# A change to a kernel

A Trainium2 kernel in Tile. Each change is traced through the code before it is run; then its result is given, and at the end why.

## The inputs

From the reference program:

~~~python
D_MODEL = 1024
BATCH = 1
SEQ = 512
DEPTH = 2
N_MIXERS = 2
N_HEADS = 16
HEAD_DIM = D_MODEL // N_HEADS
Q_BLOCK = 128
CONV_WIDTH = 3
D_FF = 4 * D_MODEL
PLE_DIM = 256
N_ATTN = (DEPTH + 1) // 2
N_CONV = DEPTH // 2
RMS_EPS = 1e-6
NEG_INF = -1e30
kernel_name = "fox_shortconv_hybrid_trunk"
_drawn_inputs = setup_inputs
def setup_inputs(seed: int = 0) -> dict:
    key = jax.random.key(seed)
    ks = jax.random.split(key, 14)
    f32 = jnp.float32
    nrm = lambda k, shape, scale: jax.random.normal(k, shape, f32) * scale
    x = jax.random.normal(ks[0], (BATCH, SEQ, D_MODEL), f32)
    p = jax.random.normal(ks[1], (DEPTH, BATCH, SEQ, PLE_DIM), f32)
    norm_g = 1.0 + nrm(ks[2], (DEPTH, 6, D_MODEL), 0.05)
    w_attn_in = nrm(ks[3], (N_ATTN, D_MODEL, 3 * D_MODEL + N_HEADS), D_MODEL ** -0.5)
    b_forget = 2.0 + nrm(ks[4], (N_ATTN, N_HEADS), 0.5)
    w_attn_out = nrm(ks[5], (N_ATTN, D_MODEL, D_MODEL), D_MODEL ** -0.5)
    w_conv_in = nrm(ks[6], (N_CONV, D_MODEL, 3 * D_MODEL), D_MODEL ** -0.5)
    conv_w = nrm(ks[7], (N_CONV, CONV_WIDTH, D_MODEL), CONV_WIDTH ** -0.5)
    w_conv_out = nrm(ks[8], (N_CONV, D_MODEL, D_MODEL), D_MODEL ** -0.5)
    w_mlp_up = nrm(ks[9], (DEPTH, D_MODEL, D_FF), D_MODEL ** -0.5)
    w_mlp_down = nrm(ks[10], (DEPTH, D_FF, D_MODEL), D_FF ** -0.5)
    w_ple_proj = nrm(ks[11], (DEPTH, PLE_DIM, D_MODEL), PLE_DIM ** -0.5)
    w_ple_gate = nrm(ks[12], (DEPTH, D_MODEL, D_MODEL), D_MODEL ** -0.5)
    return {"x": x, "p": p, "norm_g": norm_g, "w_attn_in": w_attn_in,
            "b_forget": b_forget, "w_attn_out": w_attn_out, "w_conv_in": w_conv_in,
            "conv_w": conv_w, "w_conv_out": w_conv_out, "w_mlp_up": w_mlp_up,
            "w_mlp_down": w_mlp_down, "w_ple_proj": w_ple_proj, "w_ple_gate": w_ple_gate}
def setup_inputs(seed=0):
    import zlib
    import numpy as np
    out = dict(_drawn_inputs(seed))
    spreads = {}
    factors = {}
    for name, (base, spread) in spreads.items():
        noise = np.random.default_rng([zlib.crc32(name.encode()), seed]).standard_normal(out[name].shape)
        drawn = base * np.exp(spread * noise) if base else spread * noise
        out[name] = __import__('jax').numpy.asarray(drawn.astype(out[name].dtype))
    for name, factor in factors.items():
        out[name] = (out[name] * factor).astype(out[name].dtype)
    return out
~~~

## The kernel

This version passes the check below.

~~~python
from contextlib import ExitStack
import concourse.bass as bass
import concourse.tile as tile
from concourse import mybir
from concourse._compat import with_exitstack
from concourse.masks import make_identity
F32 = mybir.dt.float32
F32R = mybir.dt.float32r
AF = mybir.ActivationFunctionType
ALU = mybir.AluOpType
PSUM = bass.MemoryType.PSUM
DRAM = bass.MemoryType.DRAM
P = 128
D = 1024
S = 512
H = 16
HD = 64
FF = 4096
KT = D // P
NB = S // P
EPS = 1e-6
NEG = -1e30
PUT_OFF = 46000
LAG = 2
AHEAD = 2
STACK = 6
PAGES = 70
RAWS = 14
LEAD = 1
V_CHUNKS = ((768, 272), (0, 512), (512, 256))
SOON = 8
O_SOON = 1
FEW = 4
BLOCKS = ((0, 0), (1, 0), (0, 1), (1, 1), (2, 1), (3, 1), (2, 0), (3, 0))
EARLY = 4
BY_HAND = 2
SCORED = 12
LEFT = 10
LATE = 0
WARM = 16
PLE_OFF = 34000
PRODUCTS = {
    1: ("A11", "B11"), 2: ("A12", "B21"), 3: ("S4", "B22"), 4: ("A22", "T4"),
    5: ("S1", "T1"), 6: ("S2", "T2"), 7: ("S3", "T3"),
}
STEPS = (1, 2, 4, 5, 6, 7, 3)
class Pair:
    def __init__(self, hi, lo):
        self.hi, self.lo = hi, lo
    def at(self, view):
        return Pair(view(self.hi), view(self.lo))
@with_exitstack
def trunk(ctx: ExitStack, tc, g4T, x, xT, pT, g, g0T, wv, wqk, bf, wo, wci, cw, wco, wup, wdn, wpp, wpg, out):
    nc = tc.nc
    pool = lambda name, bufs, **k: ctx.enter_context(tc.tile_pool(name=name, bufs=bufs, **k))
    consts = pool("consts", 1)
    raws = pool("raws", RAWS)
    normed = pool("normed", 1)
    pages = pool("pages", PAGES)
    small = pool("small", 8)
    psum = pool("psum", 8, space=PSUM)
    dram = pool("dram", 1, space=DRAM)
    def page(name, dtype=F32):
        return pages.tile([P, S], dtype, tag="pg", name=name)
    def bank(name):
        return psum.tile([P, S], F32, tag="ps", name=name)
    def stat(name, n=1, dtype=F32):
        return small.tile([P, n], dtype, tag=f"st{n}", name=name, bufs=32 if n == 1 else 8)
    ident = consts.tile([P, P], F32, tag="ident", name="ident")
    make_identity(nc, ident)
    junk = consts.tile([P, S], F32, tag="junk", name="junk")
    neg_half = consts.tile([P, 1], F32, tag="neg_half", name="neg_half")
    nc.gpsimd.memset(neg_half, -0.5)
    g4_cols = []
    loads, order, where, ready, fetched, begun = [], [], {}, {}, [], [0]
    derived = {}
    def plan(key, src):
        where[key] = len(order)
        order.append((key, len(loads)))
        loads.append(src)
    def plan_down(l, gr):
        at = {}
        for name, r, c in (("B11", 0, 0), ("B21", 1, 0), ("B12", 0, 1), ("B22", 1, 1)):
            for p in range(2):
                at[name, p] = len(loads)
                loads.append(wdn[l, c, 4 * gr + 2 * p + r])
        for i in STEPS:
            name = PRODUCTS[i][1]
            for p in range(2):
                where["dn", l, gr, name, p] = len(order)
                order.append((("dn", l, gr, name, p), at if name[0] == "T" else at[name, p]))
        derived[l, gr] = at
    def fetch(upto):
        while len(fetched) < min(upto, len(loads)):
            n = len(fetched)
            raw = raws.tile([P, S], F32, tag="raw", name=f"raw{n}")
            fetched.append(raw)
            src = loads[n]
            nc.sync.dma_start(raw[:, : src.shape[-1]], src)
    def derive(l, gr):
        at = derived.pop((l, gr))
        fetch(max(at.values()) + 1)
        B = {key: fetched[n][:, :S] for key, n in at.items()}
        for p in range(2):
            for name, a, b in (("T1", "B12", "B11"), ("T3", "B22", "B12"), ("T2", "B22", "T1"),
                               ("T4", "B21", "T2")):
                t = page(f"{name}_{l}_{gr}_{p}")
                derived[l, gr, name, p] = t
                B[name, p] = t[:, :S]
                nc.gpsimd.tensor_tensor(out=B[name, p], in0=B[a, p], in1=B[b, p], op=ALU.subtract)
    def prepare(upto):
        while begun[0] < min(upto, len(order)):
            n = begun[0]
            begun[0] += 1
            key, at = order[n]
            if key[0] == "dn" and key[1:3] in derived:
                derive(*key[1:3])
            hi, lo = page(f"wh{n}", F32R), page(f"wl{n}", F32R)
            if isinstance(at, dict):
                raw, eng, w = derived.pop(key[1:]), nc.gpsimd, S
            else:
                fetch(at + 1)
                raw, eng, w = fetched[at], nc.vector, loads[at].shape[-1]
                fetched[at] = None
            if key[0] == "pg":
                c = g4_cols[key[1]][:, key[3] : key[3] + 1]
                nc.scalar.mul(hi[:, :w], raw[:, :w], c)
                nc.vector.scalar_tensor_tensor(
                    out=lo[:, :w], in0=raw[:, :w], scalar=c, in1=hi[:, :w].bitcast(F32),
                    op0=ALU.mult, op1=ALU.subtract,
                )
            else:
                split(hi[:, :w], lo[:, :w], raw[:, :w], eng)
            ready[key] = Pair(hi[:, :w], lo[:, :w])
    def wide(*key, soon=SOON):
        prepare(where[key] + 1 + soon)
        return ready[key]
    def narrow(*key, k, c, soon=SOON):
        c += k % 2 * 256
        return wide(*key, k // 2, soon=soon).at(lambda u: u[:, c : c + P])
    for l in range(2):
        if l == 0:
            for c, (_, width) in enumerate(V_CHUNKS):
                for k in range(KT * width // 512 if width < 272 else KT):
                    plan(("v", c, k), wv[c][k])
            for i in range(KT):
                for j in range(4):
                    plan(("qk", i, j), wqk[i, j])
            for k in range(KT):
                for n in range(2):
                    plan(("o", n, k), wo[n, k])
        else:
            for i in range(0, KT, 2):
                for s, key in enumerate((("cu", i), ("b", i), ("cu", i + 1))):
                    for j in range(4):
                        plan((*key, j), wci[3 * (i // 2) + s, j])
            for n in range(2):
                for k in range(KT):
                    plan(("co", n, k), wco[n, k])
        for gr in range(8):
            for i in range(2):
                for j in range(4):
                    plan(("up", l, 2 * gr + i, j), wup[l, 2 * gr + i, j])
            if gr < 7:
                plan_down(l, gr)
                continue
            for n in range(2):
                for f in range(4):
                    plan(("dn", l, gr, n, f), wdn[l, n, 4 * gr + f])
        for k in range(2):
            plan(("p", l, k), pT[l, :, k, :])
        for n in range(2):
            for k in range(2):
                plan(("pp", l, n, k), wpp[l, n, k])
        for n in range(2):
            for k in range(KT):
                plan(("pg", l, n, k), wpg[l, n, k])
    streamed, later = [0], []
    def put_off(key, work, columns=PUT_OFF):
        later.append((streamed[0] + columns, key, work))
    def due():
        while later and later[0][0] <= streamed[0]:
            later.pop(0)[2]()
    def need(*keys):
        while any(k in keys for _, k, _ in later):
            later.pop(0)[2]()
    def mm3(ps, a, b, start, stop):
        nc.tensor.matmul(ps, a.hi, b.hi, start=start, stop=False)
        nc.tensor.matmul(ps, a.hi, b.lo, start=False, stop=False)
        nc.tensor.matmul(ps, a.lo, b.hi, start=False, stop=stop)
        streamed[0] += 3 * ps.shape[-1]
        due()
    def split(hi, lo, src, eng=nc.vector):
        nc.scalar.copy(hi, src)
        eng.tensor_tensor(out=lo, in0=src, in1=hi.bitcast(F32), op=ALU.subtract)
    def split_by(hi, lo, src, by):
        nc.scalar.mul(hi, src, by)
        nc.vector.scalar_tensor_tensor(
            out=lo, in0=src, scalar=by, in1=hi.bitcast(F32), op0=ALU.mult, op1=ALU.subtract
        )
    def gain(l, i):
        ts = [page(f"g{l}_{i}_{n}") for n in range(2)]
        for n in range(2):
            nc.sync.dma_start(
                ts[n][:, :S],
                g[6 * l + i : 6 * l + i + 1, n * S : (n + 1) * S].partition_broadcast(P),
            )
        return ts
    def rstd(parts, name):
        v, y = stat(f"{name}_v"), stat(f"{name}_y")
        nc.gpsimd.tensor_scalar(
            out=v, in0=parts[0], scalar1=parts[1], scalar2=EPS, op0=ALU.add, op1=ALU.add
        )
        nc.gpsimd.tensor_tensor(out=y, in0=v, in1=neg_half, op=ALU.pow)
        return y
    def squares(src, name):
        ss = stat(name)
        nc.scalar.activation(junk, src, AF.Square, scale=D**-0.5, accum_out=ss)
        return ss
    def stats(t, xs, name):
        return rstd([squares(xs[n][:, :S], f"{name}_q{n}_{t}") for n in range(2)], f"{name}_r{t}")
    def scaled(t, n, xs, r, gB, name):
        h = page(f"{name}_h{t}_{n}")
        nc.vector.scalar_tensor_tensor(
            out=h[:, :S], in0=xs[n][:, :S], scalar=r, in1=gB[n][:, :S],
            op0=ALU.mult, op1=ALU.mult,
        )
        return h
    def turned(t, n, h, name):
        ps = bank(f"{name}_p{t}_{n}")
        for j in range(4):
            nc.tensor.transpose(ps[:, j * P : (j + 1) * P], h[:, j * P : (j + 1) * P], ident)
        return ps
    def keep(t, n, ps, hT):
        to = lambda h: h[:, 4 * n : 4 * n + 4, t * P : (t + 1) * P]
        split(to(hT.hi), to(hT.lo), ps.rearrange("p (j c) -> p j c", j=4))
    def pre_norm(t, xs, gB, hT, name):
        r = stats(t, xs, name)
        hs = [scaled(t, n, xs, r, gB, name) for n in range(2)]
        def turn():
            for n in range(2):
                keep(t, n, turned(t, n, hs[n], name), hT)
        put_off(t, turn)
    def turn_block(t, xs, hT, name, columns):
        def turn():
            for n in range(2):
                keep(t, n, turned(t, n, xs[n], name), hT)
        put_off(t, turn, columns)
    turned_x = Pair(
        *(normed.tile([P, KT, S], F32R, tag=f"hT{s}", name=f"hT{s}") for s in "hl")
    )
    def gained(m, gB, n, name, out=None):
        mg = page(name) if out is None else out
        nc.vector.tensor_tensor(out=mg[:, :S], in0=m, in1=gB[n][:, :S], op=ALU.mult)
        return mg
    def residual(t, mg, sums, xs, name):
        r = rstd(sums, f"{name}_r{t}")
        for n in range(2):
            nc.vector.scalar_tensor_tensor(
                out=xs[n][:, :S], in0=mg[n][:, :S], scalar=r, in1=xs[n][:, :S],
                op0=ALU.mult, op1=ALU.add,
            )
    def load_x(name, t):
        xs = [page(f"{name}{t}_{n}") for n in range(2)]
        for n in range(2):
            nc.sync.dma_start(xs[n][:, :S], x[t * P : (t + 1) * P, n * S : (n + 1) * S])
        return xs
    def tokens_of(pair, t):
        return pair.at(lambda h: h[:, t * P : (t + 1) * P])
    def tokens(pair, k, t):
        return pair.at(lambda h: h[:, k, t * P : (t + 1) * P])
    def soon(t, n):
        return FEW if n else SOON
    def mixer_out(kind, lhs, xs, gB, then, opened):
        mgs, sums = {}, {}
        for t, n in BLOCKS:
            if (t, n) == (2, 0):
                prepare(where[kind, 1, KT - 1] + 1 + SOON)
            at = (t, n) in opened
            ps = opened.pop((t, n)) if at else bank(f"{kind}{n}_{t}")
            for k in range(KT - 1 if at else 0, KT):
                mm3(ps, lhs(k, t), wide(kind, n, k, soon=soon(t, n)), k == 0, k == KT - 1)
            sums[t, n] = squares(ps, f"{kind}s{n}_{t}")
            mgs[t, n] = gained(ps, gB, n, f"{kind}m{n}_{t}")
            if (t, 1 - n) in mgs:
                residual(t, *([d.pop((t, i)) for i in range(2)] for d in (mgs, sums)), xs[t],
                         f"{kind}r")
                then(t)
    def attention(hT, first_xT, g0_col, first_x, by_hand):
        b_f = consts.tile([P, H], F32, tag="bf", name="b_f")
        vs = [[page(f"v{t}_{i}", F32R) for i in range(4)] for t in range(NB)]
        n_f = NB * H
        logit = stat("logit", n_f)
        lf = Pair(stat("lf_h", n_f, F32R), stat("lf_l", n_f, F32R))
        neg_c = dram.tile([NB, H, S], F32, tag="neg_c", name="neg_c")
        def logs():
            e, u, lg = stat("f_e", n_f), stat("f_u", n_f), stat("f_l", n_f)
            neg = stat("f_n", n_f)
            nc.vector.tensor_scalar(out=neg, in0=logit, scalar1=-1.0, scalar2=None, op0=ALU.mult)
            nc.vector.tensor_tensor(out=neg, in0=logit, in1=neg, op=ALU.min)
            nc.scalar.activation(e, neg, AF.Exp)
            nc.vector.tensor_scalar(out=u, in0=e, scalar1=1.0, scalar2=None, op0=ALU.add)
            nc.scalar.activation(lg, u, AF.Ln)
            rest, ru = stat("f_r", n_f), stat("f_ru", n_f)
            nc.vector.scalar_tensor_tensor(
                out=rest, in0=u, scalar=-1.0, in1=e, op0=ALU.add, op1=ALU.subtract
            )
            nc.vector.reciprocal(ru, u)
            nc.vector.tensor_tensor(out=rest, in0=rest, in1=ru, op=ALU.mult)
            nc.vector.tensor_tensor(out=lg, in0=lg, in1=rest, op=ALU.subtract)
            logf = stat("logf", n_f)
            nc.vector.scalar_tensor_tensor(
                out=logf, in0=logit, scalar=0.0, in1=lg, op0=ALU.min, op1=ALU.subtract
            )
            split(lf.hi, lf.lo, logf)
        def sums_of_logs(tri):
            ps_c = bank("ps_c")
            for b in range(NB):
                for half in (lf.hi, lf.lo):
                    nc.tensor.matmul(
                        ps_c[:H, b * P :], half[:, b * H : (b + 1) * H], tri[:, : S - b * P],
                        start=b == 0 and half is lf.hi, stop=b == NB - 1 and half is lf.lo,
                    )
            c_T = page("c_T")
            nc.vector.tensor_copy(c_T[:H, :S], ps_c[:H, :])
            for b in range(NB):
                n = (b + 1) * P
                t = page(f"neg_c{b}")
                nc.vector.tensor_scalar(
                    out=t[:H, :n], in0=c_T[:H, :n], scalar1=c_T[:H, b * P : b * P + 1],
                    scalar2=-1.0, op0=ALU.subtract, op1=ALU.mult,
                )
                nc.sync.dma_start(neg_c[b, :, :n], t[:H, :n])
        def keep_v(c, t, ps):
            c0, width = V_CHUNKS[c]
            n_v = min(width, D - c0)
            if n_v < width:
                nc.vector.scalar_tensor_tensor(
                    out=logit[:, t * H : (t + 1) * H], in0=ps[:, n_v:width], scalar=r0[t],
                    in1=b_f, op0=ALU.mult, op1=ALU.add,
                )
            for c1 in range(0, n_v, 256):
                src = ps[:, c1 : c1 + 256].rearrange("p (h d) -> p h d", d=HD)
                block = vs[t][(c0 + c1) // 256].rearrange("p (h r) -> p h r", r=P)
                split_by(block[:, :, :HD], block[:, :, HD:], src, r0[t])
        def values(c, t):
            ps = bank(f"v{c}_{t}")
            for k in range(KT):
                w = wide("v", c, k // 2).at(lambda u: u[:, k % 2 * 256 : k % 2 * 256 + 256])
                mm3(ps[:, :256], tokens(hT, k, t), w, k == 0, k == KT - 1)
            keep_v(c, t, ps)
        stacked, probs, outs, both = {}, {}, {}, {}
        def project(i):
            own = slice(0, HD), slice(HD, P)
            q = [page(f"q{e}_{i}", F32R) for e in range(2)]
            keys = [Pair(page(f"kh{e}_{i}", F32R), page(f"kl{e}_{i}", F32R)) for e in range(2)]
            for e in range(2):
                nc.gpsimd.memset(keys[e].lo[own[1 - e], :S].bitcast(F32), 0.0)
            for s in (1, 0):
                ps = bank(f"qk{i}_{s}")
                for k in range(KT):
                    mm3(
                        ps, narrow("qk", i, k=k, c=s * P),
                        hT.at(lambda h: h[:, k, :]), k == 0, k == KT - 1,
                    )
                    if k < KT - 1:
                        yield
                scaled_ps = page(f"qk{i}_{s}")[:, :S]
                nc.vector.tensor_tensor(out=scaled_ps, in0=ps, in1=r_row[:, :S], op=ALU.mult)
                ps = scaled_ps
                if s == 0:
                    for e in range(2):
                        hi, lo = q[e][own[e], :S], q[e][own[1 - e], :S]
                        nc.scalar.mul(hi, ps[own[e], :], HD**-0.5)
                        nc.vector.scalar_tensor_tensor(
                            out=lo, in0=ps[own[e], :], scalar=HD**-0.5, in1=hi.bitcast(F32),
                            op0=ALU.mult, op1=ALU.subtract,
                        )
                else:
                    for e in range(2):
                        split(keys[e].hi[own[e], :S], keys[e].lo[own[e], :S], ps[own[e], :])
                    for e in range(2):
                        nc.scalar.copy(keys[e].hi[own[1 - e], :S], ps[own[e], :])
                yield
            stacked[i] = q, keys
        def bias(h):
            i, e = h // 2, h % 2
            if e == 0:
                both[i] = page(f"pr{i}")
            long, rest = page(f"prl{h}"), page(f"prr{h}")
            probs[h] = [
                rest[:, 384:512], both[i][:, 256 * e : 256 * e + 256], rest[:, :384], long[:, :S],
            ]
            for b, pr in enumerate(probs[h]):
                n = (b + 1) * P
                nc.sync.dma_start(pr, neg_c[b, h : h + 1, :n].partition_broadcast(P))
                nc.gpsimd.affine_select(
                    out=pr[:, b * P : n], in_=pr[:, b * P : n], compare_op=ALU.is_ge,
                    fill=NEG, base=0, pattern=[[-1, P]], channel_multiplier=1,
                )
        def scores(i, b):
            n = (b + 1) * P
            nm = max(n, 256)
            heads = [(2 * i + e, bank(f"sc{2 * i + e}_{b}")) for e in range(2)]
            for (h, ps), at, key in zip(heads, *stacked[i]):
                for s, to in enumerate((key.hi, key.lo)):
                    nc.tensor.matmul(
                        ps[:, :nm], at[:, b * P : n], to[:, :nm], start=s == 0, stop=s == 1
                    )
            for h, ps in heads:
                pr = probs[h][b]
                nmx, sm, rs = (stat(f"{s}{h}_{b}") for s in ("nmx", "sm", "rs"))
                nc.vector.tensor_tensor_reduce(
                    out=pr, in0=ps[:, :n], in1=pr, scale=-1.0, scalar=3e38, op0=ALU.add,
                    op1=ALU.min, accum_out=nmx,
                )
                nc.scalar.activation(pr, pr, AF.Exp, bias=nmx, scale=-1.0, accum_out=sm)
                nc.vector.reciprocal(rs, sm)
                nc.gpsimd.tensor_scalar(out=pr, in0=pr, scalar1=rs, scalar2=None, op0=ALU.mult)
        weights, mixed = {}, {}
        def turn(h, j):
            ps = bank(f"pT{h}_{j}")
            for b in range(j, NB):
                nc.tensor.transpose(
                    ps[:, b * P : (b + 1) * P], probs[h][b][:, j * P : (j + 1) * P], ident
                )
            lo_q = min(j * P, S - 256)
            ph, pl = page(f"ph{h}_{j}", F32R), page(f"pl{h}_{j}", F32R)
            if lo_q < j * P:
                for z in (ph, pl):
                    nc.gpsimd.memset(z[:, lo_q : j * P].bitcast(F32), 0.0)
            split(ph[:, j * P : S], pl[:, j * P : S], ps[:, j * P :])
            weights[h, j] = (ph, pl)
        def mix(h, j):
            e = h % 2
            if j == 0:
                mixed[h] = bank(f"ps_o{h}")
                if e == 0:
                    outs[h // 2] = page(f"oT{h // 2}")
            ps_o = mixed[h]
            lo_q = min(j * P, S - 256)
            v = vs[j][h // 4][:, h % 4 * P : (h % 4 + 1) * P]
            ph, pl = weights.pop((h, j))
            nc.tensor.matmul(ps_o[:, lo_q:], v, ph[:, lo_q:S], start=j == 0, stop=False)
            nc.tensor.matmul(ps_o[:, lo_q:], v, pl[:, lo_q:S], start=False, stop=j == NB - 1)
            if j == NB - 1:
                a, b = slice(64 * e, 64 * e + 64), slice(64 - 64 * e, 128 - 64 * e)
                o2 = page(f"o2{h}")
                nc.scalar.copy(o2[a, :S], ps_o[b, :])
                nc.vector.tensor_tensor(
                    out=outs[h // 2][a, :S], in0=ps_o[a, :], in1=o2[a, :S], op=ALU.add
                )
                if e == 1:
                    complete.append(h // 2)
                    split_o()
        banks_o = {}
        oT, complete, streaming = [], [], [True]
        def split_o():
            if streaming:
                return
            if not oT:
                oT.append(turned_x)
            while complete:
                k = complete.pop(0)
                split(oT[0].hi[:, k, :], oT[0].lo[:, k, :], outs.pop(k)[:, :S])
        def out_part(ts, ks):
            streaming.clear()
            split_o()
            for k in ks:
                for t in ts:
                    for n in range(2):
                        if (t, n) not in banks_o:
                            banks_o[t, n] = bank(f"o{n}_{t}")
                        w = wide("o", n, k, soon=O_SOON)
                        mm3(banks_o[t, n], tokens(oT[0], k, t), w, k == 0, False)
                        yield
        def stream():
            for i in range(1, KT):
                yield from project(i)
            yield from out_part((0,), range(6))
            yield from out_part((1,), range(6))
            prepare(where["o", 1, KT - 1] + 1)
            yield from out_part((0, 1), (6,))
        nc.sync.dma_start(b_f, bf[0:1, :].partition_broadcast(P))
        E = mybir.EngineType
        r0 = {}
        r_row, every = page("r_row"), page("every")
        nc.gpsimd.memset(every[:, :P], 1.0)
        def chunk(c, after):
            width = V_CHUNKS[c][1]
            banks = [bank(f"v{c}_{t}") for t in range(NB)]
            for k in range(KT):
                if c == 0:
                    split_by(hT.hi[:, k, :], hT.lo[:, k, :], first_xT[k][:, :S], g0_col[:, k : k + 1])
                w = wide("v", c, k, soon=0)
                for t in range(NB):
                    mm3(banks[t][:, :width], tokens(hT, k, t), w, k == 0, k == KT - 1)
                after(k)
            return banks
        with tc.manual_schedule(engines={E.PE, E.DVE, E.Activation}):
            banks = {0: chunk(0, lambda k: None)}
            def between(k):
                t = k - 1
                if 0 <= t < NB:
                    r0[t] = stats(t, first_x[t], "n0")
                    nc.gpsimd.tensor_scalar(
                        out=every[:, (t + 1) * P : (t + 2) * P] if t < NB - 1 else diag[:, :P],
                        in0=ident, scalar1=r0[t], scalar2=None, op0=ALU.mult,
                    )
                if k >= NB:
                    keep_v(0, k - NB, banks[0][k - NB])
                    prepare(where["v", 2, 0] + 1 + k - NB)
            diag = page("diag")
            banks[1] = chunk(1, between)
            prepare(where["qk", 0, 0] + 2)
            spread = bank("r_row")
            for t in range(NB):
                nc.tensor.matmul(
                    spread[:, t * P : (t + 1) * P], every[:, :P],
                    every[:, (t + 1) * P : (t + 2) * P] if t < NB - 1 else diag[:, :P],
                    start=True, stop=True,
                )
            for t in range(NB):
                keep_v(1, t, banks[1][t])
            nc.scalar.copy(r_row[:, :S], spread)
        tri = page("tri", F32R)
        ones = page("ones")
        nc.gpsimd.memset(ones[:, :S], 1.0)
        nc.gpsimd.affine_select(
            out=ones[:, :S], in_=ones[:, :S], compare_op=ALU.is_ge, fill=0.0, base=0,
            pattern=[[1, S]], channel_multiplier=-1,
        )
        nc.vector.tensor_copy(tri[:, :S], ones[:, :S])
        logs()
        for t in range(NB):
            values(2, t)
            if t == 1:
                sums_of_logs(tri)
        bias(0)
        bias(1)
        for _ in project(0):
            pass
        main = stream()
        for _ in range(8):
            next(main)
        n_sc, done = 4 * H, 8
        for c in range(-SCORED, n_sc + LAG):
            if c == n_sc - BY_HAND:
                by_hand.enter_context(tc.manual_schedule(engines={E.PE}))
            last = n_sc - SCORED - 8
            share = (
                2 * (c + SCORED + 1) if c < last
                else 112 + (c - last + 1) * (28 - LEFT) // (SCORED + 7 + LAG)
            )
            while done < max(share + AHEAD, min(share + STACK, 112)):
                next(main, None)
                done += 1
            if 0 <= c < n_sc:
                turn(c // 4, c % 4)
            if c >= LAG:
                mix((c - LAG) // 4, (c - LAG) % 4)
            if c % 2 == 0 and c + SCORED < n_sc:
                scores((c + SCORED) // 8, (c + SCORED) % 8 // 2)
            for h in range(2, H):
                if c == 8 * (h // 2) - SCORED - (7 if h % 2 == 0 else 4):
                    bias(h)
        for _ in main:
            pass
        return oT[0], banks_o
    def conv(hT):
        taps = consts.tile([P, KT, 3], F32, tag="taps", name="taps")
        nc.sync.dma_start(taps, cw)
        ys = []
        def project(key, s, name, lo, hi):
            need(*range(lo // P, hi // P))
            ps = bank(name)
            for k in range(KT):
                mm3(
                    ps[:, : hi - lo], narrow(*key, k=k, c=s * P),
                    hT.at(lambda h: h[:, k, lo:hi]), k == 0, k == KT - 1,
                )
            return ps
        def gates(i, z, lo, hi):
            n = hi - lo
            c = project(("cu", i), 0, f"c{i}_{lo}", lo, hi)
            u = project(("cu", i), 1, f"u{i}_{lo}", lo, hi)
            cs = page(f"cs{i}_{lo}")
            nc.scalar.copy(cs[:, :n], c[:, :n])
            nc.vector.tensor_tensor(
                out=z[:, lo:hi], in0=u[:, :n], in1=cs[:, :n], op=ALU.mult
            )
        def finish(i, z, y, lo, hi):
            n = hi - lo
            b = project(("b", i - i % 2), i % 2, f"b{i}_{lo}", lo, hi)
            a = page(f"za{i}_{lo}")
            nc.scalar.mul(a[:, :n], z[:, lo:hi], taps[:, i, 2:3])
            for w in (1, 0):
                c = max(2 - w - lo, 0)
                nc.vector.scalar_tensor_tensor(
                    out=a[:, c:n], in0=z[:, lo + c + w - 2 : hi + w - 2],
                    scalar=taps[:, i, w : w + 1], in1=a[:, c:n], op0=ALU.mult, op1=ALU.add,
                )
            nc.vector.tensor_tensor(out=a[:, :n], in0=b[:, :n], in1=a[:, :n], op=ALU.mult)
            split(y.hi[:, lo:hi], y.lo[:, lo:hi], a[:, :n])
        for i0 in range(0, KT, 2):
            zs, both = [], []
            for i in (i0, i0 + 1):
                zs.append(page(f"z{i}"))
                both.append(Pair(page(f"yh{i}", F32R), page(f"yl{i}", F32R)))
            for lo, hi in ((0, 256), (256, 512)) if i0 == 0 else ((0, 512),):
                gates(i0, zs[0], lo, hi)
                finish(i0, zs[0], both[0], lo, hi)
                gates(i0 + 1, zs[1], lo, hi)
                need(*range(NB))
                finish(i0 + 1, zs[1], both[1], lo, hi)
            ys += both
        return lambda k, t: tokens_of(ys[k], t)
    def mlp(l, hT, xs, then, late):
        acc = {}
        def square(out, r):
            nc.scalar.activation(out, r, AF.Square)
        def up(gr, done, soon=lambda f: SOON):
            for lo, hi in ((0, 256), (256, 512)) if gr == 0 else ((0, 512),):
                n = hi - lo
                for f in range(4):
                    need(*range(lo // P, hi // P), *(range(NB) if f == 3 else ()))
                    ps = bank(f"up{l}_{gr}_{f}_{lo}")
                    for k in range(KT):
                        mm3(
                            ps[:, :n], narrow("up", l, 2 * gr + f // 2, k=k, c=f % 2 * P, soon=soon(f)),
                            hT.at(lambda h: h[:, k, lo:hi]), k == 0, k == KT - 1,
                        )
                    r = page(f"r{l}_{gr}_{f}_{lo}")
                    nc.scalar.activation(r[:, :n], ps[:, :n], AF.Relu)
                    done(f, lo, hi, r)
        def halves(gr, f, names, src, A):
            w = S // 2 * len(names)
            part = Pair(*(page(f"{names[0]}{s}{l}_{gr}_{f}", F32R) for s in "hl"))
            split(part.hi[:, :w], part.lo[:, :w], src[:, :w])
            for name, c in zip(names, (slice(0, S // 2), slice(S // 2, S))):
                A[name, f // 2] = part.at(lambda h: h[:, c])
        def quarters(gr, f, q, s, A):
            L, R = slice(0, S // 2), slice(S // 2, S)
            sums = lambda out, a, b, op: nc.gpsimd.tensor_tensor(out=out, in0=a, in1=b, op=op)
            if f % 2 == 0:
                s[f] = page(f"s34{l}_{gr}_{f}")
                sums(s[f][:, L], q[f][:, L], q[f][:, R], ALU.subtract)
                return
            left, right = q[f - 1], q[f]
            halves(gr, f, ("A12", "A22"), right, A)
            s12, s34 = page(f"s12{l}_{gr}_{f}"), s[f - 1]
            sums(s12[:, L], left[:, R], right[:, R], ALU.add)
            sums(s12[:, R], s12[:, L], left[:, L], ALU.subtract)
            sums(s34[:, R], right[:, L], s12[:, R], ALU.subtract)
            halves(gr, f, ("S1", "S2"), s12, A)
            halves(gr, f, ("S3", "S4"), s34, A)
        def down(gr, A):
            for i in STEPS:
                a_name, b_name = PRODUCTS[i]
                banks = [bank(f"dn{l}_{gr}_{i}{s}") for s in range(2)]
                for p in range(2):
                    w = wide("dn", l, gr, b_name, p)
                    for s in range(2):
                        mm3(
                            banks[s], A[a_name, p].at(lambda h: h[:, s * P : (s + 1) * P]), w,
                            p == 0, p == 1,
                        )
                for s in range(2):
                    if gr == 0:
                        acc[i, s] = page(f"acc{l}_{i}_{s}")
                        nc.scalar.copy(acc[i, s][:, :S], banks[s])
                    else:
                        a = acc[i, s][:, :S]
                        nc.vector.tensor_tensor(out=a, in0=banks[s], in1=a, op=ALU.add)
        def combine():
            for s in range(2):
                for to, i in ((2, 1), (6, 1), (7, 6), (4, 7), (6, 5), (3, 6), (5, 7)):
                    a = acc[to, s][:, :S]
                    nc.gpsimd.tensor_tensor(out=a, in0=a, in1=acc[i, s][:, :S], op=ALU.add)
            return {
                (2 * half + s, n): acc[i, s]
                for s in range(2) for i, half, n in ((2, 0, 0), (3, 0, 1), (4, 1, 0), (5, 1, 1))
            }
        for gr in range(7):
            A, s, q = {}, {}, {f: page(f"q{l}_{gr}_{f}") for f in range(4)}
            def done(f, lo, hi, r):
                square(q[f][:, lo:hi], r[:, : hi - lo])
                if lo == 0 and f % 2 == 0:
                    halves(gr, f, ("A11",), q[f], A)
                if hi == S:
                    quarters(gr, f, q, s, A)
            up(gr, done)
            down(gr, A)
        total, hs, gB = combine(), [], []
        def done(f, lo, hi, r):
            h = Pair(*(page(f"h{s}{l}_{f}", F32R) for s in "hl"))
            nc.scalar.activation(h.hi[:, :S], r[:, :S], AF.Square)
            sq = page(f"q{l}_{f}")
            square(sq[:, :S], r[:, :S])
            nc.vector.tensor_tensor(
                out=h.lo[:, :S], in0=sq[:, :S], in1=h.hi[:, :S].bitcast(F32), op=ALU.subtract
            )
            hs.append(h)
            if f == LATE:
                gB.extend(late())
        up(7, done, lambda f: SOON + 2 * f)
        for t in range(NB):
            banks = [bank(f"dn{l}_7_{t}_{n}") for n in range(2)]
            for f, n in [(f, n) for f in range(4) for n in range(2)] if t == 0 else [
                (f, n) for n in range(2) for f in range(4)
            ]:
                w = wide("dn", l, 7, n, f, soon=14)
                mm3(banks[n], tokens_of(hs[f], t), w, f == 0, f == 3)
            for n in range(2):
                a = total[t, n][:, :S]
                nc.vector.tensor_tensor(out=a, in0=banks[n], in1=a, op=ALU.add)
            fs = [total[t, n][:, :S] for n in range(2)]
            sums = [squares(f, f"fs{l}_{t}_{n}") for n, f in enumerate(fs)]
            mg = [gained(f, gB, n, None, total[t, n]) for n, f in enumerate(fs)]
            residual(t, mg, sums, xs[t], f"mr{l}")
            then(t)
    def ple(l, hT, xs, rs, gB, then):
        def proj(t, n):
            pe = bank(f"pp{l}_{n}_{t}")
            for k in range(2):
                mm3(
                    pe, tokens_of(wide("p", l, k), t),
                    wide("pp", l, n, k), k == 0, k == 1,
                )
            return pe
        early = [proj(t, n) for t, n in BLOCKS[:EARLY]]
        mgs, sums = {}, {}
        for t, n in BLOCKS:
            need(t)
            if (t, n) == (2, 0):
                prepare(where["pg", l, 1, KT - 1] + 1 + SOON)
            pe = early.pop(0) if early else None
            if pe is None and l == 1 and (t, n) == BLOCKS[-1]:
                pe = proj(t, n)
            ps = bank(f"pg{l}_{n}_{t}")
            for k in range(KT):
                w = wide("pg", l, n, k, soon=soon(t, n))
                mm3(ps, tokens(hT, k, t), w, k == 0, k == KT - 1)
            gate = page(f"gate{l}_{n}_{t}")
            nc.scalar.activation(gate[:, :S], ps, AF.Sigmoid, scale=rs[t])
            pe = pe or proj(t, n)
            e = page(f"e{l}_{n}_{t}")
            nc.vector.tensor_tensor(out=e[:, :S], in0=pe, in1=gate[:, :S], op=ALU.mult)
            sums[t, n] = squares(e[:, :S], f"es{l}_{n}_{t}")
            mgs[t, n] = gained(e[:, :S], gB, n, f"em{l}_{n}_{t}")
            if (t, 1 - n) in mgs:
                residual(t, *([d.pop((t, i)) for i in range(2)] for d in (mgs, sums)), xs[t],
                         f"er{l}")
                then(t)
    g0_col = consts.tile([P, KT], F32, tag="g0_col", name="g0_col")
    warm = page("warm")
    nc.vector.memset(warm[:, :S], 0.0)
    first_xT = [page(f"xT{k}") for k in range(KT)]
    with tc.manual_schedule(engines={mybir.EngineType.SP, mybir.EngineType.Activation}):
        nc.scalar.dma_start(g0_col, g0T)
        for k in range(KT):
            (nc.scalar if k < 2 else nc.sync).dma_start(first_xT[k][:, :S], xT[k])
            fetch(k + 1)
        first_x = []
        for t in range(NB):
            fetch(KT + t + 1)
            first_x.append(load_x("xc", t))
    idle = bank("idle")
    for _ in range(WARM):
        nc.tensor.matmul(idle[:, :P], warm[:, :P], warm[:, :P], start=True, stop=True)
    kept = dram.tile([2, NB, 2, P, S], F32, tag="kept", name="kept")
    hT = turned_x
    by_hand = ExitStack()
    lhs, opened = attention(hT, first_xT, g0_col, first_x, by_hand)
    oT = lhs
    lhs = lambda k, t: tokens(oT, k, t)
    kind = "o"
    xs = [load_x("xb", t) for t in range(NB)]
    for l in range(2):
        if l == 1:
            lhs, kind, opened = conv(hT), "co", {}
        g1, g2 = gain(l, 1), gain(l, 2)
        hT = turned_x
        mixer_out(
            kind, lhs, xs, g1, lambda t: pre_norm(t, xs[t], g2, hT, f"n2{l}"), opened
        )
        by_hand.close()
        h2 = hT
        hT = turned_x
        rs = {}
        for t in range(NB):
            for n in range(2):
                nc.sync.dma_start(kept[l, t, n], xs[t][n][:, :S])
        def late():
            for t in range(NB):
                for n in range(2):
                    xs[t][n] = page(f"xd{l}_{t}_{n}")
                    nc.sync.dma_start(xs[t][n][:, :S], kept[l, t, n])
            g3 = gain(l, 3)
            g4_cols.append(consts.tile([P, KT], F32, tag=f"g4_{l}", name=f"g4_{l}"))
            nc.sync.dma_start(g4_cols[l], g4T[l])
            return g3
        def summed(t):
            turn_block(t, xs[t], hT, f"n4{l}", PLE_OFF)
            rs[t] = stats(t, xs[t], f"n4{l}")
        mlp(l, h2, xs, summed, late)
        h4 = hT
        g5 = gain(l, 5)
        if l == 0:
            g0 = gain(1, 0)
            hT = turned_x
            then = lambda t: pre_norm(t, xs[t], g0, hT, "n0b")
        else:
            def then(t):
                for n in range(2):
                    nc.sync.dma_start(
                        out[t * P : (t + 1) * P, n * S : (n + 1) * S], xs[t][n][:, :S]
                    )
        ple(l, h4, xs, rs, g5, then)
def layout(x, p, norm_g, w_attn_in, b_forget, w_attn_out, w_conv_in, conv_w, w_conv_out,
           w_mlp_up, w_mlp_down, w_ple_proj, w_ple_gate):
    import numpy as np
    def tiles(w, k, c):
        K, C = w.shape
        t = w.reshape(K // (P * k), k, P, C // c, c).transpose(3, 0, 2, 1, 4)
        return t.reshape(C // c, K // (P * k), P, k * c)
    wa = np.asarray(w_attn_in)[0]
    g4T = np.asarray(norm_g)[:, 4].reshape(2, KT, P).transpose(0, 2, 1)
    got = {"x": np.asarray(x)[0], "g": np.asarray(norm_g).reshape(12, D)}
    got["pT"] = np.asarray(p)[:, 0].reshape(2, S, 2, P).transpose(0, 3, 2, 1)
    for c, (c0, w) in enumerate(V_CHUNKS):
        got[f"wv{c}"] = tiles(wa[:, 2 * D + c0 : 2 * D + c0 + w], 2 if w == 256 else 1, w)[0]
    qk = np.concatenate(
        [wa[:, :D].reshape(D, KT, P), wa[:, D : 2 * D].reshape(D, KT, P)], axis=2
    ).reshape(D, 2 * D)
    got["wqk"] = tiles(qk, 2, 256)
    got["bf"] = np.asarray(b_forget)
    got["xT"] = got["x"].reshape(S, KT, P).transpose(1, 2, 0)
    got["g0T"] = np.asarray(norm_g)[0, 0].reshape(KT, P).T
    got["g4T"] = g4T
    got["wo"] = tiles(np.asarray(w_attn_out)[0], 1, S)
    b, c, u = (np.asarray(w_conv_in)[0].reshape(D, 3, KT // 2, 2, P)[:, s] for s in range(3))
    ci = np.stack([c[:, :, 0], u[:, :, 0], b[:, :, 0], b[:, :, 1], c[:, :, 1], u[:, :, 1]], axis=2)
    got["wci"] = tiles(ci.reshape(D, 3 * D), 2, 256)
    got["cw"] = np.asarray(conv_w)[0].reshape(3, KT, P).transpose(2, 1, 0)
    got["wco"] = tiles(np.asarray(w_conv_out)[0], 1, S)
    up, dn = np.asarray(w_mlp_up), np.asarray(w_mlp_down)
    got["wup"] = np.stack([tiles(up[l], 2, 256) for l in range(2)])
    got["wdn"] = np.stack([tiles(dn[l], 1, S) for l in range(2)])
    got["wpp"] = np.stack([tiles(np.asarray(w_ple_proj)[l], 1, S) for l in range(2)])
    got["wpg"] = np.stack([tiles(np.asarray(w_ple_gate)[l], 1, S) for l in range(2)])
    return {k: np.ascontiguousarray(v) for k, v in got.items()}
def kernel(**inputs):
    import concourse.bacc as bacc
    from concourse.bass_utils import run_bass_kernel_spmd
    arrays = layout(**inputs)
    nc = bacc.Bacc("TRN2", target_bir_lowering=False, num_devices=1)
    aps = {
        n: nc.dram_tensor(f"in_{n}", a.shape, mybir.dt.from_np(a.dtype), kind="ExternalInput").ap()
        for n, a in arrays.items()
    }
    aps["wv"] = [aps.pop(f"wv{c}") for c in range(3)]
    out = nc.dram_tensor("out_0", (S, D), F32, kind="ExternalOutput").ap()
    with tile.TileContext(nc, schedule_with_timeline_sim=True) as tc:
        trunk(tc, **aps, out=out)
    r = run_bass_kernel_spmd(nc, [{f"in_{n}": a for n, a in arrays.items()}], core_ids=[0])
    return r.results[0]["out_0"].reshape(1, S, D)
~~~

## The check

Each version is built for the chip and then run in the instruction-level simulator with its race detector on. The run must end, and the outputs must be finite and agree with the reference within bounds. A version can fail by a data race, a semaphore race, a deadlock, NaN or inf, wrong values, a read of memory that it has not written, or a refusal by the build. The simulator fills memory that was never written with NaN and refuses most reads of bytes that still belong to an earlier tile. Tile gives a tile its slot at its first write; tiles of one tag take their slots in the order in which the code first writes them, while other ready work may be reordered; a deadlock over slots is found when the kernel is built.

## Change 1, to the kernel above

~~~diff
--- before.py
+++ after.py
@@ -207,15 +207,18 @@
             )
         return ts
     def rstd(parts, name):
-        v, y = stat(f"{name}_v"), stat(f"{name}_y")
+        v = stat(f"{name}_v")
         nc.gpsimd.tensor_scalar(
             out=v, in0=parts[0], scalar1=parts[1], scalar2=EPS, op0=ALU.add, op1=ALU.add
         )
+        return inverse_root(v, name)
+    def inverse_root(v, name):
+        y = stat(f"{name}_y")
         nc.gpsimd.tensor_tensor(out=y, in0=v, in1=neg_half, op=ALU.pow)
         return y
-    def squares(src, name):
+    def squares(src, name, to=junk):
         ss = stat(name)
-        nc.scalar.activation(junk, src, AF.Square, scale=D**-0.5, accum_out=ss)
+        nc.scalar.activation(to, src, AF.Square, scale=D**-0.5, accum_out=ss)
         return ss
     def stats(t, xs, name):
         return rstd([squares(xs[n][:, :S], f"{name}_q{n}_{t}") for n in range(2)], f"{name}_r{t}")
@@ -728,6 +731,40 @@
                     wide("pp", l, n, k), k == 0, k == 1,
                 )
             return pe
+        def last(t, n, other, before):
+            pe = proj(t, n)
+            gate, e, mg, sq = (page(f"{s}_last") for s in ("gate", "e", "em", "es"))
+            cut = [slice(c, c + S // 2) for c in (0, S // 2)]
+            v0, v = stat("last_e"), stat("last_v")
+            for c in cut:
+                ps = bank(f"pg{l}_{n}_{t}_{c.start}")[:, : S // 2]
+                for k in range(KT):
+                    w = wide("pg", l, n, k, soon=0).at(lambda u: u[:, c])
+                    mm3(ps, tokens(hT, k, t), w, k == 0, k == KT - 1)
+                nc.scalar.activation(gate[:, c], ps, AF.Sigmoid, scale=rs[t])
+                nc.vector.tensor_tensor(out=e[:, c], in0=pe[:, c], in1=gate[:, c], op=ALU.mult)
+                if c.start == 0:
+                    q = squares(e[:, c], "last_q", junk[:, c])
+                    nc.gpsimd.tensor_scalar(
+                        out=v0, in0=before, scalar1=q, scalar2=EPS, op0=ALU.add, op1=ALU.add
+                    )
+                else:
+                    nc.vector.tensor_tensor_reduce(
+                        out=sq[:, c], in0=e[:, c], in1=e[:, c], scale=1.0 / D, scalar=v0,
+                        op0=ALU.mult, op1=ALU.add, accum_out=v,
+                    )
+                nc.vector.tensor_tensor(out=mg[:, c], in0=e[:, c], in1=gB[n][:, c], op=ALU.mult)
+            r = inverse_root(v, "last")
+            a, b = cut
+            for eng, m, at, c, q in (
+                (nc.gpsimd, mg, n, a, nc.sync), (nc.vector, other, 1 - n, slice(0, S), nc.sync),
+                (nc.vector, mg, n, b, nc.scalar),
+            ):
+                to = xs[t][at][:, c]
+                eng.scalar_tensor_tensor(
+                    out=to, in0=m[:, c], scalar=r, in1=to, op0=ALU.mult, op1=ALU.add
+                )
+                then(t, at, c, q)
         early = [proj(t, n) for t, n in BLOCKS[:EARLY]]
         mgs, sums = {}, {}
         for t, n in BLOCKS:
@@ -735,8 +772,9 @@
             if (t, n) == (2, 0):
                 prepare(where["pg", l, 1, KT - 1] + 1 + SOON)
             pe = early.pop(0) if early else None
-            if pe is None and l == 1 and (t, n) == BLOCKS[-1]:
-                pe = proj(t, n)
+            if l == 1 and (t, n) == BLOCKS[-1]:
+                last(t, n, mgs[t, 1 - n], sums[t, 1 - n])
+                break
             ps = bank(f"pg{l}_{n}_{t}")
             for k in range(KT):
                 w = wide("pg", l, n, k, soon=soon(t, n))
@@ -811,10 +849,10 @@
             hT = turned_x
             then = lambda t: pre_norm(t, xs[t], g0, hT, "n0b")
         else:
-            def then(t):
-                for n in range(2):
-                    nc.sync.dma_start(
-                        out[t * P : (t + 1) * P, n * S : (n + 1) * S], xs[t][n][:, :S]
+            def then(t, n=None, c=slice(0, S), q=nc.sync):
+                for n in range(2) if n is None else (n,):
+                    q.dma_start(
+                        out[t * P : (t + 1) * P, n * S + c.start : n * S + c.stop], xs[t][n][:, c]
                     )
         ple(l, h4, xs, rs, g5, then)
 def layout(x, p, norm_g, w_attn_in, b_forget, w_attn_out, w_conv_in, conv_w, w_conv_out,
~~~

### Trace

1. The hunks, in order.
 - `rstd` is divided. `v` stays there, and `inverse_root` allocates `y` (tag `st1`) and does the `pow` on Pool.
 - `squares` gains `to=junk`.
 - `ple` gains `last(t, n, other, before)`. It adds four `pg` pages, three stats plus `last_y`, one `pe` bank and two `pg` banks, of which 256 columns each are used.
 - The loop calls `last(...)` for l = 1 at `BLOCKS[-1]`, then `break`s.
 - The final `then` takes a half index, a column slice and a queue.

2. `rstd` split. Does moving `y` alter slot order or values? Slots come at first write, and `v` was already written before `y`. The arithmetic is the same: `v = parts[0] + parts[1] + EPS`, then `v ** -0.5`. `neg_half` is memset at the start, so every caller sees the same bytes as before.

3. `squares` default. `junk` is created above the `def`, so the default binds to a live [128,512] tile. Old callers pass 512-wide sources and still write all of it. The new call gives `e[:, 0:256]` and `junk[:, 0:256]`, which have equal shapes.

4. When is `last` entered? BLOCKS ends with (2,1), (3,1), (2,0), (3,0), so t = 3 and n = 0. `early` holds 4 entries, popped by the first four blocks, so at the eighth `pe` is None and no open bank is lost. `mgs[3,1]` and `sums[3,1]` were set at the sixth block. At that time `(3,0)` was not in `mgs`, so nothing popped them. Block (2,0) pops only the t = 2 keys. Both arguments therefore exist.

5. Does `break` skip anything? (3,0) is the last trip. The skipped tail is the residual and `then` for t = 3, which `last` does itself. `need(t)` runs above the call, so the delayed transposes that write hT for t = 3 have been traced.

6. Weights. At (2,0), `prepare(where["pg", 1, 1, KT - 1] + 1 + SOON)` is capped at `len(order)`, so every pair exists. `wide("pg", 1, 0, k, soon=0)` returns a `Pair` of 512 columns. `.at(lambda u: u[:, c])` is evaluated at once, with c = 0:256 and then 256:512. Pass one reads k = 0..7 and pass two reads the same eight pairs. Could a page be recycled between passes? No new page of weights is requested after that point, and Tile releases a page only after all its accessors. The pairs stay.

7. PSUM. Each pass opens its own bank with `start` at k = 0 and closes with `stop` at k = 7, over [128,256]. `pe` is a third bank, complete after two k steps. No two groups share a bank, so a `first_mm` clearing the has_written bits of its whole bank × quadrants (as the Trainium skill's PSUM page states) touches no other sum. Eight slots are available. The earlier gate banks and `pe` banks have readers that depend on nothing later, so no cycle forms. Reading `pe[:, 0:256]` and `pe[:, 256:512]` happens on VectorE alone, after the `pe` group.

8. Pages. Four new tiles replace the former three (gate, e, em). First writes: gate, e, mg in pass one, sq in pass two. Live at that time are about 16 for pg n = 0, 8 for pp, 4 for p, 8 for xs, 2 for g5, `mgs[3,1]` and some transients. That is well below 70.

9. Halves of each page. The first pass writes gate, e and mg in 0:256, and the second in 256:512. `sq[:, 256:512]` is written by the reduce and read by nobody. Is any half of `mg` read unwritten? The reads are `mg[:, 0:256]`, `other[:, 0:512]` and `mg[:, 256:512]`. `other` was written whole by `gained`. All are covered.

10. Variance. First half: q = sum of (e·D^-0.5)², and v0 = before + q + EPS. Second half: the reduce has op0 mult, scale 1/D and op1 add. The attention use of the same builder, `scale=-1.0, scalar=3e38, op0=add, op1=min`, shows out = scale·(in0 op0 in1), with `scalar` as the starting value of the reduction. So v = v0 + sum e²/D. EPS enters once, as in `rstd`. In numbers: 256 + 256 + 512 columns, divided by 1024. This matches, apart from rounding order.

11. Is `scalar=v0`, a [128,1] tile, legal there? The passing code gives only an immediate. The Trainium skill says of VectorE that a scalar operand may be an immediate or a [P,1] read per partition. e, v0, v and sq are all SBUF from partition 0, so no quadrant difference arises. Whether this particular builder takes a tile is not printed, so a remainder of risk stays.

12. Pool operands. `nc.gpsimd.scalar_tensor_tensor` reads mg, r and xs, all SBUF fp32, and writes xs, so PSUM is not involved. The opcode is new on this engine, where earlier Pool calls are tensor_tensor, tensor_scalar, memset and affine_select. The Trainium skill does not say whether Pool has this one. `tensor_scalar` with `scalar1=q, scalar2=EPS` has the form already used in `rstd`.

13. Ordering across engines. v0 goes from Pool to VectorE, v from VectorE to Pool, and r from Pool to VectorE and Pool. Each is a tile access, so Tile puts the wait. The manual schedules concern other regions: `by_hand.close()` was called in trip l = 0, and the opening ones are `with` blocks. Pool updates xs[3][0] columns 0:256 and VectorE 256:512, which are disjoint bytes. Aliasing `to` as in1 and out is full and exact, as in `residual`.

14. Stat slots. Tag `st1` has 32. From `sums[3,1]` onward, (2,0) writes 3 and `last` writes 4 (last_q, last_e, last_v, last_y). `rs[3]` is older, with the four (t,n) = (3,·) reads closing it. Seven or so `sums` plus two per residual follow it in `ple`: 7 + 6 + 4 = 17. That is under 32, so there is no wait on a live slot.

15. Output. The calls are `then(3,0,0:256,sync)`, `then(3,1,0:512,sync)` and `then(3,0,256:512,scalar)`. They write columns 0:256, 512:1024 and 256:512 of rows 384:512, disjoint and complete. Each DMA follows its xs write through the tile dependency. Other t call `then(t)`: n is None, both halves go out, and c is 0:512. Both sync and scalar may issue plain DMAs.

16. Weighing. Values, slots, banks and coverage all close. The riskiest new access is the reduce seeded by `scalar=v0`, closed by the [P,1] scalar rule and by step 10's formula. The Pool scalar_tensor_tensor comes next. If anything fails, a build refusal would be met first. The forecast is a pass.

Verdict before the run: it passes the check (chance of passing: 83 in 100).

### Result

The version was refused by the build.

~~~text
ValueError: I-13382: Engine Pool is invalid for TensorScalarPtr instruction. Must be DVE. A scalar_tensor_tensor runs only on the Vector engine (DVE), and the compiler refuses the program. Use nc.vector.scalar_tensor_tensor
  line 903, in kernel: trunk(tc, **aps, out=out)
  line 857, in trunk: ple(l, h4, xs, rs, g5, then)
  line 776, in ple: last(t, n, mgs[t, 1 - n], sums[t, 1 - n])
  line 764, in last: eng.scalar_tensor_tensor(
~~~

## Trying a fix

Step 12 left this open: frame 764 of `last` is `eng.scalar_tensor_tensor` with `eng` as `nc.gpsimd`, and I-13382 allows TensorScalarPtr only on DVE. Pool needs forms it has: `tensor_scalar`, then `tensor_tensor`, which keep column half `a` there. Every other printed `scalar_tensor_tensor` is already on `nc.vector`, so only one place needs mending.

~~~diff
--- before.py
+++ after.py
@@ -762,7 +762,13 @@
             ):
                 to = xs[t][at][:, c]
-                eng.scalar_tensor_tensor(
-                    out=to, in0=m[:, c], scalar=r, in1=to, op0=ALU.mult, op1=ALU.add
-                )
+                if c is a:
+                    eng.tensor_scalar(
+                        out=m[:, c], in0=m[:, c], scalar1=r, scalar2=None, op0=ALU.mult
+                    )
+                    eng.tensor_tensor(out=to, in0=to, in1=m[:, c], op=ALU.add)
+                else:
+                    eng.scalar_tensor_tensor(
+                        out=to, in0=m[:, c], scalar=r, in1=to, op0=ALU.mult, op1=ALU.add
+                    )
                 then(t, at, c, q)
         early = [proj(t, n) for t, n in BLOCKS[:EARLY]]
~~~

Both Pool forms occur in the passing kernel: an in-place `tensor_scalar` by `rs` in `scores` and an in-place add in `combine`. Half `a` of `mg` has no later reader, and no tile or slot is added. `c is a` holds only for the first entry. The refusal came after `tensor_tensor_reduce` with `scalar=v0` had been traced, so its builder accepted the tile; how the rest of the build and the run treat it is the remaining risk. Chance of passing: 88 in 100.

The patched version passed the check.

The run confirms that Pool accepts `tensor_scalar` followed by `tensor_tensor` here, and that the reduce with `scalar=v0` passes too; the patched version was not run on a chip. The patch cures the fault and adds no order between engines. It gives up the single fused instruction for half `a`, whose product now overwrites `mg`. The other place to mend is the engine in the loop's first tuple, `nc.vector` for `nc.gpsimd`.

## Why change 1 failed

The deciding rule is the builder's: a fused `scalar_tensor_tensor` belongs to the Vector engine, wherever its operands lie. Shapes, slots and ordering play no part. Before the change these lines were protected because `residual` updated the last block on `nc.vector`, while Pool was given only `tensor_tensor`, `tensor_scalar`, `memset` and `affine_select`.

On a chip. The build refuses this version, so no program exists and nothing reaches a chip.

The trace in hindsight. Step 12 went wrong. It noted "The opcode is new on this engine", which was the right place, but it left the question open after noting that the operands are SBUF fp32. Step 16 ranked it behind the reduce seeded by `scalar=v0` and forecast a pass, so legality of the operation on Pool was assumed. The printed code pointed the other way: every earlier `scalar_tensor_tensor` is on `nc.vector`, and `split`, which takes a choice of engine, passes Pool only a `tensor_tensor`. This pattern is a strong hint, not proof.

Step 11's doubt about the tile as `scalar=v0` is settled by the patched version, which keeps that call.

Step 14's total holds: 7 sums, 6 from three residuals and 4 in `last` make 17, under 32. Its "four" reads of `rs[3]` are miscounted: the Sigmoid of block (3,1) reads it once and the two half passes of `last` read it once each, three in all, which changes nothing.

To carry over. When a change moves an operation to another engine, especially through a loop variable such as `eng`, check that the engine supports that very operation; for `scalar_tensor_tensor` only the Vector engine is accepted, whatever the memory and dtype of its operands.
